# A change to a kernel

A Trainium2 kernel in raw Bass. Each change is traced through the code before it is run; then its result is given, and at the end why.

## The inputs

From the reference program:

~~~python
D_MODEL = 1024
BATCH = 1
SEQ = 1024
DEPTH = 1
CHUNK = 64
HEAD_DIM = 64
RMS_EPS = 1e-6
NEG_INF = -1e30
A_HEADS = 8
A_KV_HEADS = 2
A_GROUP = A_HEADS // A_KV_HEADS
A_WINDOW = 128
A_WIN_CHUNKS = A_WINDOW // CHUNK
A_WIDTH = A_HEADS * HEAD_DIM
B_HEADS = 4
B_VDIM = 2 * HEAD_DIM
B_WIDTH = B_HEADS * B_VDIM
B_QBLOCK = 128
MIX_WIDTH = A_WIDTH + B_WIDTH
A_Q_COLS = A_HEADS * HEAD_DIM
A_K_COLS = A_KV_HEADS * HEAD_DIM
A_V_COLS = A_KV_HEADS * HEAD_DIM
A_G_COLS = A_WIDTH
B_Q_COLS = B_HEADS * 2 * HEAD_DIM
B_K_COLS = B_HEADS * 2 * HEAD_DIM
B_V_COLS = B_WIDTH
B_G_COLS = B_WIDTH
IN_WIDTH = A_Q_COLS + A_K_COLS + A_V_COLS + A_G_COLS + B_Q_COLS + B_K_COLS + B_V_COLS + B_G_COLS
kernel_name = "hybrid_swa_sink_diffattn_alibi_sandwich"
_drawn_inputs = setup_inputs
def setup_inputs(seed: int = 0) -> dict:
    key = jax.random.key(seed)
    ks = jax.random.split(key, 12)
    f32 = jnp.float32
    return {
        "x": jax.random.normal(ks[0], (BATCH, SEQ, D_MODEL), f32),
        "w_in": jax.random.normal(ks[1], (DEPTH, D_MODEL, IN_WIDTH), f32) * D_MODEL ** -0.5,
        "w_out": jax.random.normal(ks[2], (DEPTH, MIX_WIDTH, D_MODEL), f32) * MIX_WIDTH ** -0.5,
        "pre_norm_g": 1.0 + 0.05 * jax.random.normal(ks[3], (DEPTH, D_MODEL), f32),
        "post_norm_g": 1.0 + 0.05 * jax.random.normal(ks[4], (DEPTH, D_MODEL), f32),
        "sinks": 0.5 * jax.random.normal(ks[5], (DEPTH, A_HEADS), f32),
        "lambda_q1": 0.1 * jax.random.normal(ks[6], (DEPTH, HEAD_DIM), f32),
        "lambda_k1": 0.1 * jax.random.normal(ks[7], (DEPTH, HEAD_DIM), f32),
        "lambda_q2": 0.1 * jax.random.normal(ks[8], (DEPTH, HEAD_DIM), f32),
        "lambda_k2": 0.1 * jax.random.normal(ks[9], (DEPTH, HEAD_DIM), f32),
        "subln_g": 1.0 + 0.05 * jax.random.normal(ks[10], (DEPTH, B_VDIM), f32),
    }
def setup_inputs(seed=0):
    import zlib
    import numpy as np
    out = dict(_drawn_inputs(seed))
    spreads = {}
    factors = {'sinks': 8.0, 'lambda_q1': 3.073, 'lambda_k2': 8.0}
    for name, (base, spread) in spreads.items():
        noise = np.random.default_rng([zlib.crc32(name.encode()), seed]).standard_normal(out[name].shape)
        drawn = base * np.exp(spread * noise) if base else spread * noise
        out[name] = __import__('jax').numpy.asarray(drawn.astype(out[name].dtype))
    for name, factor in factors.items():
        out[name] = (out[name] * factor).astype(out[name].dtype)
    return out
~~~

## The kernel

This version passes the check below. Parts that the changes do not touch are left out, as marked.

~~~python
import math
import concourse.bass as bass
from concourse import mybir
P = 128
SEQ, D_MODEL = 1024, 1024
CHUNK, HEAD_DIM = 64, 64
EPS = 1e-6
MASKED = -1e30
A_HEADS, A_KV = 8, 2
A_PAIRS = A_HEADS // A_KV
A_WIDTH = A_HEADS * HEAD_DIM
B_HEADS, B_WIDTH = 4, 512
TILES = SEQ // P
KT = D_MODEL // P
CHUNKS = SEQ // CHUNK
STEPS_A = CHUNKS // 2
HALF = 512
LAMBDA_INIT = 0.8 - 0.6 * math.exp(-0.3 * 0)
SCALE = 1.0 / math.sqrt(HEAD_DIM)
AQ, AK = 0, A_WIDTH
AV = AK + A_KV * HEAD_DIM
AG = AV + A_KV * HEAD_DIM
BQ = AG + A_WIDTH
BK = BQ + B_WIDTH
BV = BK + B_WIDTH
BG = BV + B_WIDTH
V_WIDTH = B_WIDTH + A_KV * HEAD_DIM
VG = V_WIDTH // 2
UNITS = [("qB", 0), ("kB", 0), ("qB", 1), ("kA", 0), ("kB", 1), ("qB", 2), ("qA", 0), ("kB", 2),
         ("qA", 1), ("qA", 2), ("qA", 3), ("qB", 3), ("kB", 3), ("gB", 0), ("gB", 1), ("gB", 2),
         ("gA", 0), ("gA", 1), ("gA", 2), ("gA", 3), ("gB", 3)]
NU = len(UNITS)
GATES = [n for n, (kind, _) in enumerate(UNITS) if kind in ("gA", "gB")]
PLAIN = [n for n, (kind, _) in enumerate(UNITS) if kind in ("qA", "kA")]
STACKED = [n for n, (kind, _) in enumerate(UNITS) if kind in ("qB", "kB")]
B_ORDER = [0, 2, 1, 3]
PASSES = 3
LOWS = 4
PIECES = 6
KP = KT * PASSES // PIECES
RAW, SPLIT = 2, 3
WARM_UP = 8
K_MAJOR = 7
V_BANKS = 4
HIGH_AGAIN = [[], [], [], [0, 1], [2, 3], [4], [5, 6], [7]]
Y_PARTS = 3
OUT_FROM = 2 * PIECES * (NU - 2) + PIECES
FIRST_PIECES = 24
B_UNITS = B_HEADS * TILES
PIECES_BESIDE = ([9, 4, 3, 4, 4, 5, 3, 7] + [5, 5, 2, 3, 6, 5, 2, 8] + [5, 5, 3, 4, 3, 5, 3, 6]
                 + [6, 6, 6, 6, 6, 5, 5, 5]
                 + [4, 7, 7, 6, 3, 6, 5, 5] + [6, 1, 5])
SCORES_FIRST = {1, 2, 3, 10, 11, 17, 18, 37}
PIECE_BETWEEN = {16, 36, 37}
OUT_EVERY = 2
def slope_a(h):
    return 2.0 ** (-8.0 * (h + 1) / A_HEADS)
def slope_b(h):
    return 2.0 ** (-8.0 * (h + 1) / B_HEADS)
def make_schedule():
    steps, later, held = [], [], []
    pieces = [(n, half, p) for n in range(NU) for half in range(2) for p in range(PIECES)]
    at = 0
    def take(count):
        nonlocal at
        for n, half, p in pieces[at:at + count]:
            if half == 0 and p == 0 and n + 2 < NU:
                steps.append(("split", n + 2))
            steps.append(("project", n, half, p))
            if half == 0 and p < LOWS and n + 2 < NU:
                steps.append(("low", n + 2, p))
            if p < PIECES - 1:
                continue
            kind, head = UNITS[n]
            if kind == "kB" and head and ("b_scores", head * TILES - 1) not in steps:
                held.append((n, half))
            else:
                store(n, half)
        at = min(at + count, len(pieces))
    def store(n, half):
        steps.append(("store", n, half))
        if n not in PLAIN:
            later.append(("gate" if n in GATES else "store_low", n, half))
    def vector_parts():
        steps.extend(later)
        later.clear()
    order = [("b", u) for u in range(3 * TILES)] + [("a", p) for p in range(STEPS_A)]
    order += [("b", u) for u in range(3 * TILES, B_UNITS)]
    place = {unit: n for n, unit in enumerate(order)}
    turns = {}
    for unit, n in place.items():
        turns.setdefault(n + 1, []).insert(0, unit)
    steps += [("split", 0), ("split", 1)]
    take(FIRST_PIECES)
    vector_parts()
    for slot in range(len(order) + 3):
        kind, now = order[slot] if slot < len(order) else (None, None)
        count = PIECES_BESIDE[slot]
        last = order[slot - 1] if 0 < slot <= len(order) else (None, None)
        if last[0] == "b" and last[1] != 3 * TILES:
            steps.append(("b_mix", last[1]))
        before = order[slot - 2] if 2 <= slot < len(order) + 2 else (None, 0)
        finishing = before[0] == "b" and before[1] % 4 == 3
        if finishing:
            steps.append(("b_finish", before[1] // 4))
        if last[0] == "a":
            steps.append(("a_weights", 2 * last[1] + 1))
        turning = sorted(turns.get(slot, []))
        first = [("b_transpose", unit, 0) if which == "b" else ("a_transpose", 2 * unit)
                 for which, unit in turning[:1]]
        if kind == "b":
            assert {("kB", now // TILES), ("qB", now // TILES)} <= set(UNITS[:at // (2 * PIECES)])
            first.append(("b_scores", now))
        elif kind == "a":
            first.append(("a_scores", now))
        if slot in SCORES_FIRST:
            first.reverse()
        steps += first[:1]
        if slot in PIECE_BETWEEN and len(first) == 2:
            take(1)
            count -= 1
        steps += first[1:]
        vector_parts()
        for n, (which, unit) in enumerate(turning):
            if n:
                steps.append(("b_transpose", unit, 0))
            if which == "b" and unit % TILES >= 4:
                if n or kind is None:
                    take(1)
# ... lines 130 to 141 left out
                    steps.append(("a_exp", 2 * now))
                steps.append(("a_transpose", 2 * unit + 1))
            now_taken = 2 if which == "a" else 1 + finishing
            take(now_taken)
            count -= now_taken
            if which == "a" and kind == "b":
                steps.append(("b_mix", now))
            if kind == "a":
                if which == "b":
                    steps.append(("a_exp", 2 * now))
                steps += [("a_exp", 2 * now + 1), ("a_weights", 2 * now), ("a_scale", 2 * now)]
            steps.append((f"{which}_values", unit))
            if which == "b" and unit % 4 == 3:
                steps.append(("b_square", unit // 4))
        if kind == "b" and not turning:
            steps.append(("b_exp", now))
        if kind == "a":
            steps.append(("a_scale", 2 * now + 1))
        take(1)
        count -= 1
        if kind != "a":
            vector_parts()
        if finishing:
            steps.append(("b_finish_transpose", before[1] // 4))
        take(max(0, count))
    last = (NU - 1) * 2 * PIECES
    outs = list(range(KT))
    while at < len(pieces):
        take(1)
        vector_parts()
        if outs and at >= OUT_FROM and at % OUT_EVERY == 0:
            steps.append(("split_out", outs.pop(0)))
        if at == last + PIECES + 1:
            steps += [("y_split", 0), ("y_split", 1)]
    steps += [("split_out", k) for k in outs]
    for t in range(TILES):
        if t + 2 < TILES:
            steps.append(("y_split", t + 2))
        steps += [("out_project", t, 0), ("out_project", t, 1), ("post", t)]
    return steps
SCHEDULE = make_schedule()
def hybrid_layer(nc, x, xT, w_in, w_out, g_columns, post_norm_g, sinks, lambda_q1, lambda_k1,
                 lambda_q2, lambda_k2, subln_g, out):
    F32, F32R = mybir.dt.float32, mybir.dt.float32r
    ALU, ACT = mybir.AluOpType, mybir.ActivationFunctionType
    base = (nc.sbuf_base + 31) // 32 * 32
    KB = 1024
    def place(name, at_kb, shape, dtype=F32):
        return nc.alloc_sbuf_tensor_at(name, shape, dtype, offset=base + int(at_kb * KB))
# ... lines 191 to 213 left out
    on_b = place("on_b", 201.75, [P, 4, P])
    gate = place("gate", 203.75, [P, HALF])
    junk = place("junk", 205.75, [P, P])
# ... lines 217 to 225 left out
    ones = place("ones", 119.5, [P, P])
    wo_hi = place("wo_hi", 96, [P, KT, D_MODEL], F32R)
    wo_lo = place("wo_lo", 128, [P, KT, D_MODEL], F32R)
    wo_raw = place("wo_raw", 128, [P, KT, D_MODEL])
    post_g = place("post_g", 201.75, [P, D_MODEL])
    x_res = place("x_res", 76, [P, 2, D_MODEL])
    y_out = place("y_out", 88, [P, 2, D_MODEL])
    taken = [0]
    def column(width):
        taken[0] += width
        assert taken[0] <= 392
        return small[:, taken[0] - width:taken[0]]
    g_column = column(KT)
    x_scale = column(TILES)
    min_b = column(2 * B_UNITS)
    sum_b = column(2 * B_UNITS)
    x_mean = sum_b[:, 0:TILES]
    inv_b = column(2 * B_UNITS)
    mix_b = column(B_UNITS)
    square_b = column(4)
    mean_b = column(4)
    rms_b = column(4)
    scale_b = column(4)
    min_a = column(4 * A_PAIRS)
    sum_a = column(4 * A_PAIRS)
    sink_arg = column(4 * A_PAIRS)
    sink_w = column(4 * A_PAIRS)
    total_a = column(4 * A_PAIRS)
    inv_a = column(4 * A_PAIRS)
    neg_half = column(TILES)
    sink_in = column(A_HEADS)
    neg_sink = column(A_PAIRS)
    neg_slope = column(A_PAIRS)
    q_scale = column(A_PAIRS)
    sub_g = column(1)
    out_g = column(1)
    lam_dot = column(2)
    lam_exp = column(2)
    lam_dif = column(1)
    neg_lam = column(1)
    y_square = square_b
    y_mean = mean_b
    y_scale = rms_b
    scores = nc.alloc_psum_tensor("scores", [P, 2048], F32)
    proj = nc.alloc_psum_tensor("proj", [P, 2, HALF], F32)
    banks = nc.alloc_psum_tensor("banks", [P, 1024], F32)
    turned = banks[:, 0:512]
    mixed = banks[:, 512:1024]
    x_sums = mixed[:, VG:VG + TILES]
    scale_rows = banks
    def sem(name):
        return nc.alloc_semaphore(name)
# ... lines 278 to 311 left out
    wv_hi_late = sem("wv_hi_late")
    wv_lo_late = sem("wv_lo_late")
    v_projected = sem("v_projected")
    v_stored = sem("v_stored")
    w_hi_ready = sem("w_hi_ready")
    w_lo_ready = sem("w_lo_ready")
    projected = sem("projected")
    plain_stored = sem("plain_stored")
    stack_hi = sem("stack_hi")
    stack_lo = sem("stack_lo")
    tanh_done = sem("tanh_done")
    gate_done = sem("gate_done")
    gated = sem("gated")
    b_scored = sem("b_scored")
    b_biased = sem("b_biased")
    b_exped = sem("b_exped")
    b_inverted = sem("b_inverted")
    b_ratio = sem("b_ratio")
    b_mixed = sem("b_mixed")
    b_valued = sem("b_valued")
    b_squared = sem("b_squared")
    b_meaned = sem("b_meaned")
    b_rooted = sem("b_rooted")
    b_scaled = sem("b_scaled")
    turned_full = sem("turned_full")
    turned_read = sem("turned_read")
    mixed_read = sem("mixed_read")
    a_scored = sem("a_scored")
    a_biased = sem("a_biased")
    a_sinked = sem("a_sinked")
    a_exped = sem("a_exped")
    a_summed = sem("a_summed")
    a_inverted = sem("a_inverted")
    a_weighted = sem("a_weighted")
    a_valued = sem("a_valued")
    wo_hi_ready = sem("wo_hi_ready")
    wo_lo_ready = sem("wo_lo_ready")
    y_hi_ready = sem("y_hi_ready")
    y_lo_ready = sem("y_lo_ready")
    out_projected = sem("out_projected")
    y_squared = sem("y_squared")
    y_meaned = sem("y_meaned")
    y_rooted = sem("y_rooted")
    y_weighted = sem("y_weighted")
    y_added = sem("y_added")
    def by_chunk(tokens):
        return tokens.rearrange("p (c q) -> p c q", q=CHUNK)
    def a_half(j, half):
        return qT_A[:, j // 2, half * CHUNKS // 2:(half + 1) * CHUNKS // 2, j % 2, :]
    def a_scores_at(c, j):
        return 1024 * (c // 2 % 2) + 512 * (j // 2) + 2 * P * (c % 2) + P * (j % 2)
    def a_weights_of(c):
        return a_weights[c // 2 % 2][:, c % 2]
    def y_parts(t, to):
        tokens = slice(P * t, P * t + P)
        a_parts = [(to[:, 2 * r:2 * r + 2, tokens].rearrange("p s (c q) -> p s c q", q=CHUNK),
                    qT_A[:, r, 2 * t:2 * t + 2].rearrange("p c s q -> p s c q")) for r in range(2)]
        return a_parts + [(to[:, A_PAIRS:KT, tokens], out_B[:, :, tokens])]
    def token_parts(k):
        return [slice(0, HALF), slice(HALF, SEQ)] if k < 2 else [slice(0, SEQ)]
    def part_count(k, part=None):
        before = sum(len(token_parts(m)) for m in range(k))
        return before + (len(token_parts(k)) if part is None else part + 1)
    def v_bank(n):
        if n < 4:
            return scores[:, HALF * n:HALF * n + VG]
        if n < 6:
            return proj[:, n - 4, 0:VG]
        if n < TILES:
            return (mixed if n < K_MAJOR else turned)[:, 0:VG]
        bank = n % V_BANKS
        return scores[:, HALF * bank:HALF * bank + VG]
    def wait_v_bank(engine, n):
        earlier = n - TILES if n < TILES + V_BANKS else n - V_BANKS
        engine.wait_ge(v_stored, earlier + 1)
    def halves_done(kind, index, half):
        return 2 * UNITS.index((kind, index)) + half + 1
    def plain_count(kind, index, half):
        return 2 * PLAIN.index(UNITS.index((kind, index))) + half + 1
    def stack_count(n, half):
        parts = [2 if UNITS[m][0] == "qB" else 4 for m in STACKED]
        at = STACKED.index(n)
        return 2 * sum(parts[:at]) + parts[at] * (half + 1)
    turned_users = [s for s in SCHEDULE
                    if s[0] in ("b_transpose", "b_finish_transpose", "a_transpose")]
    def turned_count(*step):
        return turned_users.index(step) + 1
    mixed_users = [s for s in SCHEDULE if s[0] == "a_values" or s[0] == "b_values" and s[1] % 4 == 3]
    def mixed_before(step):
        at = SCHEDULE.index(step)
        return sum(SCHEDULE.index(s) < at for s in mixed_users)
    def mixed_parts(u, r):
        parts = [1 + (v % TILES >= TILES // 2) for v in range(u + 1)]
        return sum(parts[:u]) + min(r + 1, parts[u])
    def gate_count(n, half):
        return 2 * GATES.index(n) + half + 1
    def proj_user(n, half):
        return 2 * TILES + 2 * n + half
    def wait_proj_free(engine, filling):
        before = filling - 2
# ... lines 412 to 419 left out
        elif n in STACKED:
# ... lines 421 to 424 left out
    def unit_columns(n):
        kind, i = UNITS[n]
        if kind == "kA":
            return [(AK, P)]
        if kind in ("qA", "gA"):
            first = (AQ if kind == "qA" else AG) + HEAD_DIM * i
            return [(first, HEAD_DIM), (first + A_PAIRS * HEAD_DIM, HEAD_DIM)]
        return [({"qB": BQ, "kB": BK, "gB": BG}[kind] + P * i, P)]
    def out_rows(k):
        if k < A_PAIRS:
            return [(HEAD_DIM * k, HEAD_DIM), (HEAD_DIM * (k + A_PAIRS), HEAD_DIM)]
        return [(A_WIDTH + P * B_ORDER[k - A_PAIRS], P)]
    def load_count(n):
        return sum(16 * len(unit_columns(m)) for m in range(n % RAW, n + 1, RAW))
    v_runs = [(BV + VG, B_WIDTH - VG, 0), (AV, P, B_WIDTH - VG)]
    x_slabs = xT.rearrange("(k p) t -> p k t", p=P)
    with nc.Block() as block:
        @block.sync
        def _(sp):
# ... lines 444 to 451 left out
            def load_small():
                sp.dma_start(sink_in, sinks[0:1, :].to_broadcast([P, A_HEADS])).then_inc(small_loaded, 16)
                sp.dma_start(sub_g, subln_g.rearrange("a e -> e a")).then_inc(small_loaded, 16)
                for v, vector in enumerate((lambda_q1, lambda_k1, lambda_q2, lambda_k2)):
                    sp.dma_start(lam_in[:, v, 0:HEAD_DIM],
                                 vector[0:1, :].to_broadcast([P, HEAD_DIM])).then_inc(small_loaded, 16)
            def load_w(n):
                if n >= RAW:
                    sp.wait_ge(w_hi_ready, n - RAW + 1)
                    sp.wait_ge(w_lo_ready, LOWS * (n - RAW + 1))
                to = 0
                for first, count in unit_columns(n):
                    sp.dma_start(w_raw[:, n % RAW, :, to:to + count],
                                 w_cols[:, :, first:first + count]).then_inc(w_loaded[n % RAW], 16)
                    to += count
            def load_wo(k):
                to = 0
                for first, count in out_rows(k):
                    sp.dma_start(wo_raw[to:to + count, k, :],
                                 w_out[0, first:first + count, :]).then_inc(wo_loaded[k], 16)
                    to += count
# ... lines 473 to 481 left out
            for n in range(2, NU):
                load_w(n)
            sp.wait_ge(turned_full, len(turned_users))
            for k in range(KT):
                load_wo(k)
            sp.wait_ge(projected, 2 * NU)
            sp.wait_ge(gated, 2 * len(GATES))
            sp.dma_start(post_g[:, :],
                         post_norm_g[0:1, :].to_broadcast([P, D_MODEL])).then_inc(post_g_loaded, 16)
            for t in range(TILES):
                if t >= 2:
# ... lines 493 to 497 left out
        def _(pool):
            def low_weights(n, part):
                k = slice(part * KT // LOWS, (part + 1) * KT // LOWS)
                pool.wait_ge(w_hi_ready, n + 1)
                nc.gpsimd.tensor_tensor(w_lo[:, n % SPLIT, k], w_raw[:, n % RAW, k],
                                        w_hi[:, n % SPLIT, k].bitcast(F32), ALU.subtract).then_inc(w_lo_ready, 1)
            def root(out_, in_, width, done):
                nc.gpsimd.tensor_tensor(out_, in_, neg_half[:, 0:width], ALU.pow).then_inc(done, 1)
            nc.gpsimd.memset(ones[:, :], 1.0).then_inc(ones_made, 1)
            nc.gpsimd.memset(neg_half, -0.5).then_inc(half_made, 1)
            nc.gpsimd.memset(ident[:, :], 0.0).then_inc(ident_made, 1)
            pool.wait_ge(ident_made, 1)
            nc.gpsimd.affine_select(out=ident[:, :], in_=ident[:, :], compare_op=ALU.not_equal, fill=1.0,
                                    base=0, pattern=[[-1, P]], channel_multiplier=1).then_inc(ident_made, 1)
            nc.gpsimd.iota(dist_b[:, :], [[-1, SEQ]], base=SEQ - P, channel_multiplier=1,
                           allow_small_or_imprecise_dtypes=True).then_inc(dist_made, 1)
            nc.gpsimd.iota(dist_a[:, 1, :], [[-1, P]], base=CHUNK, channel_multiplier=1,
                           allow_small_or_imprecise_dtypes=True).then_inc(dist_made, 1)
            pool.wait_ge(half_made, 1)
            for part in range(KT // 2):
                if part == 2:
                    pool.wait_ge(x_meaned, 1)
                    root(x_scale, x_mean, TILES, x_scaled)
                k = slice(2 * part, 2 * part + 2)
                pool.wait_ge(wv_hi_late, part + 1)
                nc.gpsimd.tensor_tensor(wv_lo[:, 1, k], wv_raw[:, 1, k], wv_hi[:, 1, k].bitcast(F32),
                                        ALU.subtract).then_inc(wv_lo_late, 1)
            for n in (0, 1):
                for part in range(LOWS):
                    low_weights(n, part)
            for step, *i in SCHEDULE:
                if step == "low":
                    low_weights(*i)
                elif step == "b_square":
                    f = i[0]
                    pool.wait_ge(b_squared, 4 * f + 4)
                    nc.gpsimd.tensor_scalar(mean_b, square_b, 1.0 / P, EPS, ALU.mult,
                                            ALU.add).then_inc(b_meaned, 1)
                    pool.wait_ge(b_meaned, f + 1)
                    if f:
                        pool.wait_ge(b_scaled, f)
                    root(rms_b, mean_b, 4, b_rooted)
                elif step == "a_scale":
                    c = i[0]
                    pool.wait_ge(a_inverted, c + 1)
                    w = a_weights_of(c)
                    r = inv_a[:, 4 * (c % 4):4 * (c % 4) + 4].unsqueeze(2).to_broadcast([P, A_PAIRS, P])
                    nc.gpsimd.tensor_tensor(w, w, r, ALU.mult).then_inc(a_weighted, 1)
                elif step == "post":
                    t = i[0]
                    pool.wait_ge(y_meaned, t + 1)
                    root(y_scale[:, t % 2:t % 2 + 1], y_mean[:, t % 2:t % 2 + 1], 1, y_rooted)
        @block.scalar
        def _(act):
            def high_x(k):
                for part, tokens in enumerate(token_parts(k)):
                    act.wait_ge(x_loaded[k + part if k == 0 else k + 1], 16)
                    nc.scalar.activation(hT_hi[:, k, tokens], x_all[:, k, tokens], ACT.Copy,
                                         scale=g_column[:, k:k + 1]).then_inc(h_hi_ready, 1)
            def square_x(k):
                if k >= 3:
                    act.wait_ge(squares_added, k - 2)
                to = squared[k % 2] if k else square_sum
                nc.scalar.activation(to[:, :], x_all[:, k, :], ACT.Square).then_inc(x_squared, 1)
            def store_v(n):
                g, t = divmod(n, TILES)
                act.wait_ge(v_projected, n + 1)
                nc.scalar.activation(v_sb[:, t, VG * g:VG * (g + 1)], v_bank(n), ACT.Copy,
                                     scale=x_scale[:, t:t + 1]).then_inc(v_stored, 1)
            def high_again(t):
                tokens = slice(P * t, P * t + P)
                act.wait_ge(x_normed, KT)
                act.wait_ge(v_projected, TILES + t + 1)
                nc.scalar.activation(hT_hi[:, :, tokens], x_all[:, :, tokens], ACT.Copy).then_inc(h_hi_again, 1)
            def high_weights(n):
                act.wait_ge(w_loaded[n % RAW], load_count(n))
                if n >= SPLIT:
                    act.wait_ge(projected, 2 * (n - SPLIT) + 2)
                nc.scalar.activation(w_hi[:, n % SPLIT], w_raw[:, n % RAW], ACT.Copy).then_inc(w_hi_ready, 1)
# ... lines 577 to 603 left out
            for step, *i in SCHEDULE:
                if step == "split" and i[0] >= 2:
                    high_weights(i[0])
                elif step == "split_out":
                    k = i[0]
                    act.wait_ge(wo_loaded[k], 16 * len(out_rows(k)))
                    act.wait_ge(turned_full, len(turned_users))
                    nc.scalar.activation(wo_hi[:, k, :], wo_raw[:, k, :], ACT.Copy).then_inc(wo_hi_ready, 1)
                elif step == "store":
# ... lines 613 to 617 left out
                    if kind == "qB":
                        for m in range(2):
                            own = slice(HEAD_DIM * m, HEAD_DIM * (m + 1))
                            nc.scalar.activation(q_stack[head][m][own, tokens], source[own, :], ACT.Copy,
                                                 scale=SCALE / slope_b(head)).then_inc(stack_hi, 1)
                    elif kind == "kB":
                        if head:
# ... lines 625 to 633 left out
                    elif kind == "qA":
                        act.wait_ge(slopes_made, 4 * A_PAIRS)
                        nc.scalar.activation(a_half(head, half), by_chunk(source), ACT.Copy,
                                             scale=q_scale[:, head:head + 1]).then_inc(plain_stored, 1)
                    else:
                        g = gate_count(n, half) - 1
                        if g:
                            act.wait_ge(gated, g)
                        nc.scalar.activation(gate[:, :], source, ACT.Tanh, scale=0.5).then_inc(tanh_done, 1)
                elif step == "b_exp":
                    u = i[0]
                    keys = P * (u % TILES + 1)
                    for m in range(2):
                        w = weights_1[:, 0:keys] if m else weights_0[:, u % 2, 0:keys]
                        act.wait_ge(b_biased, 2 * u + m + 1)
                        nc.scalar.activation(w, w, ACT.Exp, scale=-1.0, bias=min_b[:, 2 * u + m:2 * u + m + 1],
                                             accum_out=sum_b[:, 2 * u + m:2 * u + m + 1]).then_inc(b_exped, 1)
                elif step == "b_transpose":
                    u, r = i
                    blocks = min(4, u % TILES + 1 - 4 * r)
                    if u:
                        act.wait_ge(b_valued, u)
                    if u == 3 * TILES:
                        act.wait_ge(a_valued, STEPS_A)
                    act.wait_ge(turned_full, turned_count("b_transpose", u, r))
                    nc.scalar.activation(weightsT[:, 4 * r:4 * r + blocks, :],
                                         turned[:, 0:P * blocks].rearrange("p (b q) -> p b q", q=P),
                                         ACT.Copy).then_inc(turned_read, 1)
                elif step == "b_square":
                    f = i[0]
                    act.wait_ge(b_valued, 4 * f + 4)
                    if f:
                        act.wait_ge(b_meaned, f)
                    for j in range(4):
                        u = 4 * f + j
                        if 4 * f + j:
                            act.wait_ge(b_squared, 4 * f + j)
                        nc.scalar.activation(junk[:, :], mixed[:, P * j:P * j + P], ACT.Square,
                                             scale=inv_b[:, 2 * u:2 * u + 1],
                                             accum_out=square_b[:, j:j + 1]).then_inc(b_squared, 1)
                elif step == "b_finish_transpose":
                    f = i[0]
                    act.wait_ge(turned_full, turned_count("b_finish_transpose", f))
                    act.wait_ge(consts_made, 5)
                    tokens = slice(HALF * (f % 2), HALF * (f % 2) + HALF)
                    nc.scalar.activation(out_B[:, B_ORDER.index(f // 2), tokens], turned[:, :],
                                         ACT.Copy, scale=out_g).then_inc(turned_read, 1)
                elif step == "a_exp":
                    c = i[0]
                    s = 4 * (c % 4)
                    for j in range(A_PAIRS):
                        w = a_weights_of(c)[:, j, :]
                        act.wait_ge(a_biased, 4 * c + j + 1)
                        nc.scalar.activation(w, w, ACT.Exp, scale=-1.0, bias=min_a[:, s + j:s + j + 1],
                                             accum_out=sum_a[:, s + j:s + j + 1]).then_inc(a_exped, 1)
                    act.wait_ge(a_sinked, c + 1)
                    nc.scalar.activation(sink_w[:, s:s + 4], sink_arg[:, s:s + 4], ACT.Exp).then_inc(a_exped, 1)
                elif step == "a_transpose":
                    c = i[0]
                    if c >= 2:
                        act.wait_ge(a_valued, c // 2)
                    else:
                        act.wait_ge(b_valued, 3 * TILES)
                    act.wait_ge(turned_full, turned_count("a_transpose", c))
                    nc.scalar.activation(a_weightsT[:, c % 2], turned[:, :].rearrange("p (j q) -> p j q", q=P),
                                         ACT.Copy).then_inc(turned_read, 1)
# ... lines 700 to 707 left out
                elif step == "out_project":
# ... lines 709 to 716 left out
                    nc.scalar.activation(turned, scores[:, at:at + HALF], ACT.Square, scale=D_MODEL ** -0.5,
                                         accum_out=y_square[:, s:s + 1]).then_inc(y_squared, 1)
                elif step == "post":
                    t = i[0]
# ... lines 721 to 726 left out
        def _(dve):
            def low_x(k):
                for part, tokens in enumerate(token_parts(k)):
                    dve.wait_ge(h_hi_ready, part_count(k, part))
                    nc.vector.scalar_tensor_tensor(hT_lo[:, k, tokens], x_all[:, k, tokens], g_column[:, k:k + 1],
                                                   hT_hi[:, k, tokens].bitcast(F32), ALU.mult,
                                                   ALU.subtract).then_inc(h_lo_ready, 1)
            def low_wv(k):
                if k:
                    dve.wait_ge(wv_hi_ready, k)
                else:
                    dve.wait_ge(wv_first, 1)
                nc.vector.tensor_tensor(wv_lo[:, 0, k], wv_raw[:, 0, k], wv_hi[:, 0, k].bitcast(F32),
                                        ALU.subtract).then_inc(wv_lo_ready, 1)
            def add_squares(k):
                dve.wait_ge(x_squared, k + 1)
                if k > 1:
                    dve.wait_ge(squares_added, k - 1)
                nc.vector.tensor_tensor(square_sum[:, :], square_sum[:, :], squared[k % 2][:, :],
                                        ALU.add).then_inc(squares_added, 1)
            def constants():
                dve.wait_ge(small_loaded, 16 * 6)
                for d in range(2):
                    a, b = (lam_in[:, v, 0:HEAD_DIM] for v in (2 * d, 2 * d + 1))
                    nc.vector.tensor_tensor_reduce(out=junk[:, HEAD_DIM * d:HEAD_DIM * (d + 1)], in0=a, in1=b,
                                                   scale=1.0, scalar=0.0, op0=ALU.mult, op1=ALU.add,
                                                   accum_out=lam_dot[:, d:d + 1]).then_inc(consts_made, 1)
                for side, part in enumerate((slice(0, CHUNK), slice(CHUNK, P))):
                    nc.vector.tensor_scalar(neg_sink[part, :], sink_in[part, side::2], -1.0, None,
                                            ALU.mult).then_inc(consts_made, 1)
                nc.vector.tensor_scalar(out_g, sub_g, 0.5 * (1.0 - LAMBDA_INIT), None,
                                        ALU.mult).then_inc(consts_made, 1)
                for j in range(A_PAIRS):
                    for side, part in enumerate((slice(0, CHUNK), slice(CHUNK, P))):
# ... lines 761 to 768 left out
                for d in (dist_b[:, :], dist_a[:, 1, :]):
                    nc.vector.scalar_tensor_tensor(d, d, -1.0, d, ALU.mult, ALU.min).then_inc(dist_ready, 1)
                dve.wait_ge(dist_ready, 3)
                nc.vector.memset(dist_b[0:CHUNK, SEQ - CHUNK:SEQ], MASKED).then_inc(dist_ready, 1)
                nc.vector.tensor_copy(dist_a[:, 0, CHUNK:P], dist_a[:, 1, CHUNK:P]).then_inc(dist_ready, 1)
                nc.vector.memset(dist_a[:, 0, 0:CHUNK], MASKED).then_inc(dist_ready, 1)
            def make_lambda():
                dve.wait_ge(lam_exped, 1)
                nc.vector.tensor_tensor(lam_dif, lam_exp[:, 1:2], lam_exp[:, 0:1],
                                        ALU.subtract).then_inc(consts_made, 1)
                dve.wait_ge(consts_made, 6)
                nc.vector.tensor_scalar(neg_lam, lam_dif, LAMBDA_INIT, None, ALU.subtract).then_inc(consts_made, 1)
# ... lines 781 to 790 left out
            dve.wait_ge(x_summed, 1)
            nc.vector.tensor_scalar(x_mean, x_sums, 1.0 / D_MODEL, EPS, ALU.mult, ALU.add).then_inc(x_meaned, 1)
            dve.wait_ge(x_scaled, 1)
            for t in range(TILES):
                nc.vector.tensor_scalar(diagonals[:, P * t:P * t + P], ident[:, :], x_scale[:, t:t + 1], None,
                                        ALU.mult).then_inc(diagonals_made, 1)
            constants()
            dve.wait_ge(scale_spread, 2)
            for k in range(KT):
                nc.vector.scalar_tensor_tensor(x_all[:, k, :], x_all[:, k, :], g_column[:, k:k + 1],
                                               scale_rows[:, :], ALU.mult, ALU.mult).then_inc(x_normed, 1)
            for t in range(TILES):
                tokens = slice(P * t, P * t + P)
# ... lines 804 to 811 left out
            for step, *i in SCHEDULE:
                if step == "store_low":
# ... lines 814 to 818 left out
                    for m in range(2):
                        own = slice(HEAD_DIM * m, HEAD_DIM * (m + 1))
                        other = slice(HEAD_DIM * (1 - m), HEAD_DIM * (2 - m))
                        if kind == "qB":
                            q = q_stack[head][m]
                            nc.vector.scalar_tensor_tensor(
                                q[other, tokens], source[own, :], SCALE / slope_b(head), q[own, tokens].bitcast(F32),
                                ALU.mult, ALU.subtract).then_inc(stack_lo, 1)
                        else:
                            for part in (own, other):
# ... lines 829 to 831 left out
                elif step == "gate":
# ... lines 833 to 839 left out
                    nc.vector.scalar_tensor_tensor(gate[:, :], gate[:, :], 1.0, source,
                                                   ALU.add, ALU.mult).then_inc(gate_done, 1)
                    dve.wait_ge(gate_done, g + 1)
                    if kind == "gB":
                        dve.wait_ge(turned_read, turned_count("b_finish_transpose", 2 * head + half))
                    else:
                        dve.wait_ge(mixed_read, mixed_users.index(("a_values", STEPS_A - 1)) + 1)
                    nc.vector.tensor_tensor(o, by_chunk(gate[:, :]), o, ALU.mult).then_inc(gated, 1)
                elif step == "split_out":
                    k = i[0]
# ... lines 850 to 852 left out
                elif step == "b_mix":
# ... lines 854 to 856 left out
                    pair = slice(2 * u, 2 * u + 2)
                    nc.vector.reciprocal(inv_b[:, pair], sum_b[:, pair]).then_inc(b_inverted, 1)
                    dve.wait_ge(b_inverted, u + 1)
                    nc.vector.tensor_scalar(mix_b[:, u:u + 1], sum_b[:, 2 * u:2 * u + 1],
                                            inv_b[:, 2 * u + 1:2 * u + 2], neg_lam, ALU.mult,
                                            ALU.mult).then_inc(b_ratio, 1)
                    dve.wait_ge(b_ratio, u + 1)
                    for first in range(0, keys, HALF):
                        part = slice(first, min(first + HALF, keys))
                        w0, w1 = weights_0[:, u % 2, part], weights_1[:, part]
                        nc.vector.scalar_tensor_tensor(w0, w1, mix_b[:, u:u + 1], w0, ALU.mult,
                                                       ALU.add).then_inc(b_mixed, 1)
                elif step == "b_scores":
                    u = i[0]
                    keys = P * (u % TILES + 1)
                    if u >= 2:
                        dve.wait_ge(turned_full, turned_count("b_transpose", u - 2, ((u - 2) % TILES) // 4))
                    if u:
                        dve.wait_ge(b_mixed, mixed_parts(u - 1, 1))
                    if u == 3 * TILES:
                        dve.wait_ge(turned_full, turned_count("a_transpose", CHUNKS - 3))
                    if u == 3 * TILES + 1:
                        dve.wait_ge(turned_full, turned_count("a_transpose", CHUNKS - 1))
                    for m in range(2):
                        dve.wait_ge(b_scored, 2 * u + m + 1)
                        nc.vector.tensor_tensor_reduce(
                            out=weights_1[:, 0:keys] if m else weights_0[:, u % 2, 0:keys],
                            in0=scores[:, 1024 * m:1024 * m + keys],
                            in1=dist_b[:, SEQ - keys:SEQ], scale=-slope_b(u // TILES), scalar=-MASKED,
                            op0=ALU.add, op1=ALU.min,
                            accum_out=min_b[:, 2 * u + m:2 * u + m + 1]).then_inc(b_biased, 1)
                elif step == "b_finish":
                    f = i[0]
                    dve.wait_ge(b_rooted, f + 1)
                    inv_0 = inv_b[:, 8 * f:8 * f + 8].rearrange("p (u m) -> p u m", m=2)[:, :, 0]
                    nc.vector.tensor_tensor(scale_b, rms_b, inv_0, ALU.mult).then_inc(b_scaled, 1)
                    dve.wait_ge(b_scaled, f + 1)
                    if f:
                        dve.wait_ge(turned_full, turned_count("b_finish_transpose", f - 1))
                    nc.vector.tensor_tensor(on_b[:, :, :], mixed.rearrange("p (u e) -> p u e", e=P),
                                            scale_b.unsqueeze(2).to_broadcast([P, 4, P]),
                                            ALU.mult).then_inc(mixed_read, 1)
                elif step == "a_scores":
                    p = i[0]
                    if p == 0:
                        dve.wait_ge(slopes_made, 4 * A_PAIRS)
                        dve.wait_ge(b_mixed, mixed_parts(3 * TILES - 1, 1))
                    elif p == 1:
                        dve.wait_ge(turned_full, turned_count("b_transpose", 3 * TILES - 1, 1))
                    else:
                        dve.wait_ge(turned_full, turned_count("a_transpose", 2 * p - 3))
                    dve.wait_ge(a_scored, p + 1)
                    for c in (2 * p, 2 * p + 1):
                        s = 4 * (c % 4)
                        for j in range(A_PAIRS):
                            nc.vector.tensor_tensor_reduce(
                                out=a_weights_of(c)[:, j, :],
                                in0=scores[:, a_scores_at(c, j):a_scores_at(c, j) + P],
                                in1=dist_a[:, min(c, 1), :], scale=neg_slope[:, j:j + 1],
                                scalar=neg_sink[:, j:j + 1], op0=ALU.add, op1=ALU.min,
                                accum_out=min_a[:, s + j:s + j + 1]).then_inc(a_biased, 1)
                        dve.wait_ge(a_biased, 4 * c + 4)
                        nc.vector.tensor_tensor(sink_arg[:, s:s + 4], min_a[:, s:s + 4], neg_sink,
                                                ALU.subtract).then_inc(a_sinked, 1)
                elif step == "a_weights":
# ... lines 922 to 924 left out
                    nc.vector.tensor_tensor(total_a[:, s:s + 4], sum_a[:, s:s + 4], sink_w[:, s:s + 4],
                                            ALU.add).then_inc(a_summed, 1)
                    dve.wait_ge(a_summed, c + 1)
                    nc.vector.reciprocal(inv_a[:, s:s + 4], total_a[:, s:s + 4]).then_inc(a_inverted, 1)
                elif step == "a_values":
                    p = i[0]
                    dve.wait_ge(a_valued, p + 1)
                    nc.vector.tensor_scalar(qT_A[:, :, 2 * p:2 * p + 2].rearrange("p r c s q -> p r c (s q)"),
                                            mixed.rearrange("p (c r x) -> p r c x", c=2, r=2),
                                            0.5, None, ALU.mult).then_inc(mixed_read, 1)
                elif step == "y_split":
                    t = i[0]
# ... lines 937 to 940 left out
                elif step == "post":
# ... lines 942 to 947 left out
                    for half in range(2):
# ... lines 949 to 951 left out
                        if half:
                            nc.vector.scalar_tensor_tensor(
                                y_mean[:, t % 2:t % 2 + 1], y_square[:, s:s + 1], EPS, y_square[:, s + 1:s + 2],
                                ALU.add, ALU.add).then_inc(y_meaned, 1)
                        nc.vector.tensor_tensor(y_out[:, t % 2, cols], scores[:, at:at + HALF], post_g[:, cols],
                                                ALU.mult).then_inc(y_weighted, 1)
                    dve.wait_ge(y_weighted, 2 * t + 2)
                    dve.wait_ge(res_loaded[t % 2], 16 * (t // 2 + 1))
                    dve.wait_ge(y_rooted, t + 1)
                    for half in range(2):
                        cols = slice(HALF * half, HALF * half + HALF)
                        nc.vector.scalar_tensor_tensor(y_out[:, t % 2, cols], y_out[:, t % 2, cols],
                                                       y_scale[:, t % 2:t % 2 + 1], x_res[:, t % 2, cols],
                                                       ALU.mult, ALU.add).then_inc(y_added, 1)
        @block.tensor
        def _(pe):
            V_PASSES = ((hT_hi, wv_hi), (hT_lo, wv_hi), (hT_hi, wv_lo))
            def project_v(n, k, p):
                g, t = divmod(n, TILES)
                h, w = V_PASSES[p]
                return nc.tensor.matmul(v_bank(n), h[:, k, P * t:P * t + P], w[:, g, k, :],
                                        start=(k == 0 and p == 0), stop=(k == KT - 1 and p == PASSES - 1))
# ... lines 974 to 1021 left out
            for step, *i in SCHEDULE:
# ... lines 1023 to 1043 left out
                elif step == "b_scores":
                    u = i[0]
                    head, block_ = divmod(u, TILES)
                    keys = P * (block_ + 1)
                    pe.wait_ge(stack_lo, max(stack_count(UNITS.index((kind, head)), block_ // 4)
                                             for kind in ("qB", "kB")))
                    if u == 3 * TILES:
# ... lines 1051 to 1064 left out
                elif step == "b_transpose":
                    u, r = i
                    pe.wait_ge(b_mixed, mixed_parts(u, r))
                    if u or r:
                        pe.wait_ge(turned_read, turned_count("b_transpose", u, r) - 1)
                    for b in range(4 * r, min(4 * r + 4, u % TILES + 1)):
                        last = nc.tensor.transpose(turned[:, P * (b - 4 * r):P * (b - 4 * r) + P],
                                                   weights_0[:, u % 2, P * b:P * b + P], ident[:, :])
                    last.then_inc(turned_full, 1)
                elif step == "b_values":
                    u = i[0]
                    head, blocks = u // TILES, u % TILES + 1
                    pe.wait_ge(turned_read, turned_count("b_transpose", u, (blocks - 1) // 4))
                    if u % 4 == 0 and mixed_before((step, *i)):
                        pe.wait_ge(mixed_read, mixed_before((step, *i)))
                    for b in range(blocks):
                        last = nc.tensor.matmul(mixed[:, P * (u % 4):P * (u % 4) + P], weightsT[:, b, :],
# ... lines 1082 to 1147 left out
INPUTS = ["x", "xT", "w_in", "w_out", "g_columns", "post_norm_g", "sinks", "lambda_q1", "lambda_k1",
          "lambda_q2", "lambda_k2", "subln_g"]
def kernel(**inputs):
# ... lines 1151 to 1158 left out
    args = [nc.dram_tensor(name, a.shape, mybir.dt.from_np(a.dtype), kind="ExternalInput").ap()
            for name, a in arrays.items()]
    out = nc.dram_tensor("out", (1, SEQ, D_MODEL), mybir.dt.float32, kind="ExternalOutput").ap()
# ... lines 1162 to 1165 left out
~~~

## The check

Each version is built for the chip and then run in the instruction-level simulator with its race detector on. The run must end, and the outputs must be finite and agree with the reference within bounds. A version can fail by a data race, a semaphore race, a deadlock, NaN or inf, wrong values, a read of memory that it has not written, or a refusal by the build. The simulator fills memory that was never written with NaN and refuses most reads of bytes that still belong to an earlier tile.

## Change 1, to the kernel above

~~~diff
--- before.py
+++ after.py
@@ -81,9 +81,9 @@
         steps.append(("store", n, half))
         if n not in PLAIN:
             later.append(("gate" if n in GATES else "store_low", n, half))
-    def vector_parts():
-        steps.extend(later)
-        later.clear()
+    def vector_parts(*kinds):
+        steps.extend(part for part in later if not kinds or part[0] in kinds)
+        later[:] = [part for part in later if kinds and part[0] not in kinds]
     order = [("b", u) for u in range(3 * TILES)] + [("a", p) for p in range(STEPS_A)]
     order += [("b", u) for u in range(3 * TILES, B_UNITS)]
     place = {unit: n for n, unit in enumerate(order)}
@@ -102,9 +102,13 @@
         before = order[slot - 2] if 2 <= slot < len(order) + 2 else (None, 0)
         finishing = before[0] == "b" and before[1] % 4 == 3
         if finishing:
-            steps.append(("b_finish", before[1] // 4))
+            steps.append(("b_root", before[1] // 4))
         if last[0] == "a":
             steps.append(("a_weights", 2 * last[1] + 1))
+        if kind != "a":
+            vector_parts("gate")
+        if finishing:
+            steps.append(("b_finish", before[1] // 4))
         turning = sorted(turns.get(slot, []))
         first = [("b_transpose", unit, 0) if which == "b" else ("a_transpose", 2 * unit)
                  for which, unit in turning[:1]]
@@ -160,7 +164,7 @@
         take(1)
         count -= 1
         if kind != "a":
-            vector_parts()
+            vector_parts("store_low")
         if finishing:
             steps.append(("b_finish_transpose", before[1] // 4))
         take(max(0, count))
@@ -244,8 +248,8 @@
     mix_b = column(B_UNITS)
     square_b = column(4)
     mean_b = column(4)
+    floor_b = column(4)
     rms_b = column(4)
-    scale_b = column(4)
     min_a = column(4 * A_PAIRS)
     sum_a = column(4 * A_PAIRS)
     sink_arg = column(4 * A_PAIRS)
@@ -330,9 +334,10 @@
     b_mixed = sem("b_mixed")
     b_valued = sem("b_valued")
     b_squared = sem("b_squared")
+    b_summed = sem("b_summed")
+    b_floored = sem("b_floored")
     b_meaned = sem("b_meaned")
     b_rooted = sem("b_rooted")
-    b_scaled = sem("b_scaled")
     turned_full = sem("turned_full")
     turned_read = sem("turned_read")
     mixed_read = sem("mixed_read")
@@ -528,14 +533,11 @@
             for step, *i in SCHEDULE:
                 if step == "low":
                     low_weights(*i)
-                elif step == "b_square":
+                elif step == "b_root":
                     f = i[0]
-                    pool.wait_ge(b_squared, 4 * f + 4)
-                    nc.gpsimd.tensor_scalar(mean_b, square_b, 1.0 / P, EPS, ALU.mult,
-                                            ALU.add).then_inc(b_meaned, 1)
                     pool.wait_ge(b_meaned, f + 1)
                     if f:
-                        pool.wait_ge(b_scaled, f)
+                        pool.wait_ge(mixed_read, mixed_users.index(("b_values", 4 * f - 1)) + 1)
                     root(rms_b, mean_b, 4, b_rooted)
                 elif step == "a_scale":
                     c = i[0]
@@ -663,14 +665,9 @@
                     f = i[0]
                     act.wait_ge(b_valued, 4 * f + 4)
                     if f:
-                        act.wait_ge(b_meaned, f)
-                    for j in range(4):
-                        u = 4 * f + j
-                        if 4 * f + j:
-                            act.wait_ge(b_squared, 4 * f + j)
-                        nc.scalar.activation(junk[:, :], mixed[:, P * j:P * j + P], ACT.Square,
-                                             scale=inv_b[:, 2 * u:2 * u + 1],
-                                             accum_out=square_b[:, j:j + 1]).then_inc(b_squared, 1)
+                        act.wait_ge(turned_full, turned_count("b_finish_transpose", f - 1))
+                    nc.scalar.activation(on_b[:, :, :], mixed.rearrange("p (u e) -> p u e", e=P),
+                                         ACT.Square).then_inc(b_squared, 1)
                 elif step == "b_finish_transpose":
                     f = i[0]
                     act.wait_ge(turned_full, turned_count("b_finish_transpose", f))
@@ -885,16 +882,25 @@
                             in1=dist_b[:, SEQ - keys:SEQ], scale=-slope_b(u // TILES), scalar=-MASKED,
                             op0=ALU.add, op1=ALU.min,
                             accum_out=min_b[:, 2 * u + m:2 * u + m + 1]).then_inc(b_biased, 1)
+                elif step == "b_root":
+                    f = i[0]
+                    sum_0 = sum_b[:, 8 * f:8 * f + 8].rearrange("p (u m) -> p u m", m=2)[:, :, 0]
+                    dve.wait_ge(b_squared, f + 1)
+                    if f:
+                        dve.wait_ge(b_rooted, f)
+                    nc.vector.tensor_reduce(square_b, on_b[:, :, :], mybir.AxisListType.X,
+                                            ALU.add).then_inc(b_summed, 1)
+                    nc.vector.scalar_tensor_tensor(floor_b, sum_0, EPS, sum_0, ALU.mult,
+                                                   ALU.mult).then_inc(b_floored, 1)
+                    dve.wait_ge(b_summed, f + 1)
+                    dve.wait_ge(b_floored, f + 1)
+                    nc.vector.scalar_tensor_tensor(mean_b, square_b, 1.0 / P, floor_b, ALU.mult,
+                                                   ALU.add).then_inc(b_meaned, 1)
                 elif step == "b_finish":
                     f = i[0]
                     dve.wait_ge(b_rooted, f + 1)
-                    inv_0 = inv_b[:, 8 * f:8 * f + 8].rearrange("p (u m) -> p u m", m=2)[:, :, 0]
-                    nc.vector.tensor_tensor(scale_b, rms_b, inv_0, ALU.mult).then_inc(b_scaled, 1)
-                    dve.wait_ge(b_scaled, f + 1)
-                    if f:
-                        dve.wait_ge(turned_full, turned_count("b_finish_transpose", f - 1))
                     nc.vector.tensor_tensor(on_b[:, :, :], mixed.rearrange("p (u e) -> p u e", e=P),
-                                            scale_b.unsqueeze(2).to_broadcast([P, 4, P]),
+                                            rms_b.unsqueeze(2).to_broadcast([P, 4, P]),
                                             ALU.mult).then_inc(mixed_read, 1)
                 elif step == "a_scores":
                     p = i[0]
~~~

### Trace

1. Hunks in order.
 - `vector_parts(*kinds)` flushes only the named kinds and keeps the others in `later`.
 - At slot start, `b_root` takes the old place of `b_finish`. Then come `a_weights`, the gate parts (only if `kind != "a"`) and `b_finish`.
 - The slot-end flush is restricted to `store_low`.
 - Columns: `floor_b` (4) is added and `scale_b` (4) is removed.
 - Semaphores: `b_summed` and `b_floored` are added, `b_scaled` is removed.
 - Pool: the `b_square` branch goes, and `b_root` only does the power into `rms_b`.
 - Scalar: `b_square` becomes one Square of all of `mixed` into `on_b`, with one `b_squared`.
 - Vector: `b_root` is new (reduce, floor, mean), and `b_finish` multiplies `mixed` by `rms_b`.

2. Is the arithmetic the same? Old: m·inv·(mean(m²inv²)+EPS)^-0.5. New: m·(mean(m²)+EPS·sum²)^-0.5. Pulling inv² out of the root gives the same value, since inv = 1/sum. `sum_0` takes columns 8f, 8f+2, 8f+4, 8f+6, the m=0 sums that `inv_0` inverted. The scalar_tensor_tensor order (in0·scalar, then op1 in1) gives sum·EPS·sum, and then square/128 + floor. The exponentials are taken relative to the extreme in `min_b`, so sums run from about 1 to 1024 and the squares stay moderate. The values agree.

3. Shapes and legality. `on_b` is [P,4,P]. Reducing over X leaves [P,4], which is `square_b`. ScalarE and VectorE may both read PSUM, and the output is SBUF. Pool touches only `mean_b`, `neg_half` and `rms_b`, all SBUF. The reduce passes axis and then op by position; no printed line shows that builder's argument order, so this stays a small unknown. The column total is unchanged, so `taken[0] <= 392` holds.

4. `on_b`, round f. Scalar writes after `turned_full >= turned_count("b_finish_transpose", f - 1)`, so the tensor engine's read of the previous contents is complete, and so is the vector write that fed it. Vector reduces after `b_squared >= f+1`. Its overwrite in `b_finish` waits `b_rooted >= f+1`, which follows `b_meaned`, which follows `b_summed`: the reduce has completed. The removed `turned_full` wait before that overwrite is carried by `b_squared`, because Scalar waited for it.

5. First round, f=0: Scalar writes `on_b` earlier than Vector once did. Could an early buffer in the unprinted placements share the bytes, such as `lam_in`? Scalar waits `b_valued >= 4`. That follows `turned_read`, `turned_full` and `b_mixed`, and `b_mix` uses `neg_lam`, computed from the lambda dots after `lam_exped`. Reads of `lam_in` are behind that chain. Other aliases cannot be seen.

6. Small columns. `square_b` and `floor_b` of round f are written after `b_rooted >= f`, hence after the mean of f-1 read them. `mean_b` is rewritten only after waiting `b_summed` and `b_floored`, and the same `b_rooted` wait covers Pool's read. The Trainium skill's VectorE page says the DRAIN does not make a same-engine read-after-write safe; both producers are waited on here. `rms_b`: Pool waits `mixed_read` at the index of ("b_values", 4f-1), plus 1. For f=1 that is 1. For f=6 it is 6 (unit 23, before the eight `a_values`). For f=7 it is 15. Each is exactly the increment of `b_finish` f-1, the last reader.

7. `sum_b` reads. Unit 3 is mixed in slot 4, and `b_root` 0 runs in slot 5 after it. Unit 31 has order index 39, is mixed in slot 40, and is rooted in slot 41. `b_mix` already read these sums on Vector, behind its wait in unprinted lines. Later exponentials write other columns.

8. The `mixed` bank. Scalar reads after `b_valued >= 4f+4`. Vector reads after `b_rooted`, hence after Scalar is done. The tensor engine writes unit 4f+4 only after `mixed_read`. No two engines meet in the bank. The `a_values` wait on the tensor engine is unprinted and its count is unaltered, as `mixed_users` keeps its order.

9. Cycle around slots 24 and 25? Pool's `b_root` 5 now sits behind `a_scale` 1 (end of slot 24), which needs `a_inverted` 2, made by Vector's `a_weights` 1. Vector's slot 25 reads `b_root` 5, `a_weights` 1, `b_finish` 5. So `a_weights` 1 is issued before the wait on `b_rooted`. Vector's `b_root` 5 needs Scalar's Square from slot 24, which needs `b_values` 23 and finish transpose 4 (slot 21). There is no cycle.

10. Do delayed gates starve `proj` or `gate`? Cumulative pieces: 24 at the start, 133 after slot 23, then 139, 145, 151, 157, 163, 168, 173, 178 (slot 31), 182, 189, 196, 202, 205, 211, 216, 221 (slot 39), 227, 228, 233. Gate halves end at 162 (slot 28), 168 (29), 174 (31), 180 (32), 186 (33), 192 (34), 198 (35), 204 (36), 210 (37), 216 (38), 222 (40), 228 (41). That is never two in one slot, so Scalar's `act.wait_ge(gated, g)` always refers to a gate issued by Vector no later than the start (or the middle, for kind a) of the current slot. Half h starts six pieces after half h-2 ended, and no slot spans both events, so the tensor engine never waits for a gate behind its own later work.

11. Vector reaches a slot-start gate after `b_mix` and `b_root`. Those need the exponential and Square of the previous slot. The Square precedes the tail takes on Scalar; the exponential's place in a turning slot is partly unprinted. The gate precedes `b_finish`, so Pool being held by tail `low` parts, held by Scalar, held by a gate, does not close a loop.

12. Could a deferred `store_low` close one? It is flushed mid-slot after `b_finish`. A loop would need a tail of at least eight pieces in the slot before a finish. Slots 4, 8, 12, 16, 20, 24, 36 and 40 take 4, 5, 6, 5, 3, 6, 3 and 6 in all. None reaches it.

13. Gate waits. gB heads 0 to 2 need finish transposes 0 to 5, the last in slot 25. gA's first half ends in slot 35, and `a_values` 7 ran in slot 32. gB 3 ends at 246 and 252, in the final loop after finish 7 (slot 41), where plain `vector_parts()` flushes everything. Gate order among themselves is preserved, so the `gated` counts hold.

14. Reuse at the end. `y_square`, `y_mean` and `y_scale` alias `square_b`, `mean_b` and `rms_b`. Scalar waits for every `turned_full` before `wo_hi`, so round 7's chain is complete before it writes `y_square`. `post_g` over `on_b` is loaded after all `turned_full`. Both close.

15. Weighing: no fault follows from the printed lines. The riskiest new access is Scalar's write of squares into `on_b`, closed by `act.wait_ge(turned_full, turned_count("b_finish_transpose", f - 1))`. The remaining doubt lies in the positional reduce arguments and the unprinted waits. The version is expected to pass.

Verdict before the run: it passes the check (chance of passing: 86 in 100).

### Result

The version passed the check.

## Why change 1 passed

A near version deadlocked:

~~~text
DeadlockException: Deadlock detected!
simulate(): machine quiescent with 20 timeline(s) still parked — deadlock:
  core 0 I-175: parked on SemWait { wait: SyncWait { sync_type: semaphore, id: 166, ant_name: Some("w_lo_ready"), wait_mode: sem_ge_imm, wait_value: Some(56), wait_reg: None }, receive_overhead_ns: 0 }
  core 0 I-2044: parked on SemWait { wait: SyncWait { sync_type: semaphore, id: 185, ant_name: Some("b_rooted"), wait_mode: sem_ge_imm, wait_value: Some(6), wait_reg: None }, receive_overhead_ns: 7 }
[cut]
~~~

From that version to this one:

~~~diff
--- before.py
+++ after.py
@@ -104,10 +104,10 @@
         if finishing:
             steps.append(("b_root", before[1] // 4))
+        if last[0] == "a":
+            steps.append(("a_weights", 2 * last[1] + 1))
         if kind != "a":
             vector_parts("gate")
         if finishing:
             steps.append(("b_finish", before[1] // 4))
-        if last[0] == "a":
-            steps.append(("a_weights", 2 * last[1] + 1))
         turning = sorted(turns.get(slot, []))
         first = [("b_transpose", unit, 0) if which == "b" else ("a_transpose", 2 * unit)
~~~

The easiest break is the vector queue in the slot after the first sliding-window unit. At the end of the previous slot Pool is given `a_scale` 1, which waits `a_inverted` 2. Only the vector step `a_weights` 1 raises that count. Pool's `b_root` 5 stands behind `a_scale` 1, so `b_rooted` 6 cannot come until `a_weights` 1 has run. The line that keeps this right is `steps.append(("a_weights", 2 * last[1] + 1))`, placed before `("b_finish", before[1] // 4)`, whose vector branch begins with `dve.wait_ge(b_rooted, f + 1)`.

In the near version `a_weights` came after `b_finish`. Its message shows a wait for `b_rooted` at 6, which is f = 5. The parked `w_lo_ready` wait at 56 is LOWS × 14, the wait in `load_w(15)`. Pool had not finished the low parts of unit 13, some of which likely stand behind the blocked `a_scale` 1. The message does not print Pool's own wait, since it is cut, but the code leaves little else. The old kernel could put `b_finish` first because Pool did its root under `b_square`, before that `a_scale` in the schedule. The rule comes from the code: each engine takes its steps in schedule order. The new buffers are closed by the `turned_full`, `b_rooted` and `mixed_read` waits.

The trace in hindsight. The forecast was right, and step 9 decided it: it named the `a_scale` 1, `a_weights` 1, `b_root` 5 loop and the order that avoids it, which the near version's message confirms at `b_rooted` 6. Recounting the piece sums, gate halves, slot sizes and `mixed_users` indices gives the trace's numbers. Steps 5, 8 and 11 rested partly on left-out lines (placements, the tensor engine's `a_values` wait, the exponential's place in a turning slot), and step 3 left open the positional arguments of `tensor_reduce`. The pass settles those doubts for the build and the simulator; no chip was run.

To carry over. When a step on one engine is moved later in a shared schedule, list what that engine must finish first, and check that whatever the other engine issues before its new wait includes the step that feeds those earlier instructions.
